# A change to a kernel

A Trainium2 kernel in Tile for eight cores. Each change is traced through the code before it is run; then its result is given, and at the end why.

## The inputs

From the reference program:

~~~python
D_MODEL = 1024
BATCH = 1
SEQ = 512
DEPTH = 2
N_MIXERS = 4
EPS = 1e-6
D_FF = 2816
REL_BUCKETS = 32
REL_MAX_DIST = 2048
REL_HEADS = 8
A_HEADS = 8
A_HEAD_DIM = D_MODEL // A_HEADS
IDX_HEADS = 8
IDX_DIM = 64
TOPK_MAX = 256
Q_BLOCK = 128
A_SPLITS = (D_MODEL, 2 * D_MODEL, 3 * D_MODEL,
            3 * D_MODEL + IDX_HEADS * IDX_DIM,
            3 * D_MODEL + IDX_HEADS * IDX_DIM + IDX_DIM)
A_IN = 3 * D_MODEL + IDX_HEADS * IDX_DIM + IDX_DIM + IDX_HEADS
B_CHUNK = 128
B_HALF = 3 * D_MODEL
B_GROUPS = 8
C_KERNEL = 31
D_PAIRS = ((128, 1), (512, 4), (2048, 16))
D_NGROUPS = len(D_PAIRS)
D_HEADS = 8
D_HEAD_DIM = 64
D_BLOCK = 128
D_SPAN = D_BLOCK * max(dil for _, dil in D_PAIRS)
D_IN = 3 * D_NGROUPS * D_HEADS * D_HEAD_DIM
D_OUT = D_HEADS * D_HEAD_DIM
kernel_name = "hybrid_interleaved_dsa_gmlp_conv_dilated"
_drawn_inputs = setup_float32
def setup_float32(seed: int = 0) -> dict:
    key = jax.random.key(0)
    ks = jax.random.split(key, 32)
    nrm = lambda k, shape, s: jax.random.normal(k, shape, jnp.float32) * s
    nA, nB, nC, nD = n_uses(0), n_uses(1), n_uses(2), n_uses(3)
    D = D_MODEL
    return {
        "x": nrm(ks[0], (BATCH, SEQ, D), 1.0),
        "norm_g": 1.0 + nrm(ks[1], (DEPTH, 3, D), 0.05),
        "final_g": 1.0 + nrm(ks[2], (D,), 0.05),
        "ffn_w_in": nrm(ks[3], (DEPTH, 2, D, 2 * D_FF), D ** -0.5),
        "ffn_w_out": nrm(ks[4], (DEPTH, 2, D_FF, D), D_FF ** -0.5),
        "rel_table": nrm(ks[5], (REL_BUCKETS, REL_HEADS), 0.5),
        "a_w_in": nrm(ks[6], (nA, D, A_IN), D ** -0.5),
        "a_w_out": nrm(ks[7], (nA, D, D), D ** -0.5),
        "b_w_in": nrm(ks[8], (nB, D, 2 * B_HALF), D ** -0.5),
        "b_b_in": nrm(ks[9], (nB, 2 * B_HALF), 0.02),
        "b_ln_g": 1.0 + nrm(ks[10], (nB, B_HALF), 0.05),
        "b_ln_b": nrm(ks[11], (nB, B_HALF), 0.02),
        "b_w_sp": nrm(ks[12], (nB, B_GROUPS, B_CHUNK, B_CHUNK), B_CHUNK ** -0.5),
        "b_b_sp": 1.0 + nrm(ks[13], (nB, B_GROUPS, B_CHUNK), 0.05),
        "b_w_out": nrm(ks[14], (nB, B_HALF, D), B_HALF ** -0.5),
        "c_w_pw1": nrm(ks[15], (nC, D, 2 * D), D ** -0.5),
        "c_b_pw1": nrm(ks[16], (nC, 2 * D), 0.02),
        "c_w_dw": nrm(ks[17], (nC, C_KERNEL, D), C_KERNEL ** -0.5),
        "c_b_dw": nrm(ks[18], (nC, D), 0.02),
        "c_ln_g": 1.0 + nrm(ks[19], (nC, D), 0.05),
        "c_ln_b": nrm(ks[20], (nC, D), 0.02),
        "c_w_pw2": nrm(ks[21], (nC, D, D), D ** -0.5),
        "c_b_pw2": nrm(ks[22], (nC, D), 0.02),
        "d_w_in": nrm(ks[23], (nD, D, D_IN), D ** -0.5),
        "d_w_out": nrm(ks[24], (nD, D_OUT, D), D_OUT ** -0.5),
    }
def setup_float32(seed=0):
    import zlib
    import numpy as np
    out = dict(_drawn_inputs(seed))
    spreads = {}
    factors = {'b_b_in': 3.843, 'b_ln_g': 3.371, 'b_ln_b': 8.0, 'b_b_sp': 3.186}
    for name, (base, spread) in spreads.items():
        noise = np.random.default_rng([zlib.crc32(name.encode()), seed]).standard_normal(out[name].shape)
        drawn = base * np.exp(spread * noise) if base else spread * noise
        out[name] = __import__('jax').numpy.asarray(drawn.astype(out[name].dtype))
    for name, factor in factors.items():
        out[name] = (out[name] * factor).astype(out[name].dtype)
    return out
def setup_inputs():
    return {k: jnp.asarray(v).astype(jnp.bfloat16) for k, v in setup_float32(0).items()}
~~~

## The kernel

This version passes the check below. Parts that the changes do not touch are left out, as marked.

~~~python
import math
import ml_dtypes
import numpy as np
import concourse.bass as bass
from concourse import mybir
AF = mybir.ActivationFunctionType
ALU = mybir.AluOpType
AX = mybir.AxisListType
BF = mybir.dt.bfloat16
F32 = mybir.dt.float32
C8 = ("core_a", "core_b", "hbm")
G = [list(range(8))]
D = 1024
S = 512
T = 128
NCH = S // T
FF = 352
EPS = 1e-6
NEG = -1e30
REPL = -3e38
def input_shard_spec():
    return {
# ... lines 23 to 32 left out
def _bucket(d):
    d = np.maximum(d, 0)
    df = np.maximum(d, 1).astype(np.float32)
    large = 16 + (np.log(df / np.float32(16)) / np.float32(math.log(2048 / 16)) * np.float32(16)).astype(np.int32)
    large = np.minimum(large, 31)
    return np.where(d < 16, d, large)
def _consts():
    bf = ml_dtypes.bfloat16
    ident = np.eye(128, dtype=np.float32)
# ... lines 42 to 62 left out
def kernel(tc, ins, outs):
# ... lines 64 to 66 left out
    c_main = nc.inline_tensor(cmain, name="c_main")
    c_cm = nc.inline_tensor(ccm, name="c_cm")
    scr = nc.dram_tensor("bias_scr", [1, 640], BF)
    pid = nc.sync.partition_id()
    PE, ACT, DVE, POOL = "PE", "ACT", "DVE", "POOL"
    COL = 0.066 / 128
    class Bk:
        def __init__(self, kind):
            self.kind, self.n, self.tile, self.end = kind, 0, None, 0.0
        def __getitem__(self, i):
            return self.tile[i]
    tasks = []
    class Tk:
        def __init__(self, eng, dur, fn, deps=(), pr=5, take=(), rel=(), lat=0.2, nb=0.0, tab=None):
            self.eng, self.dur, self.fn, self.pr, self.lat, self.nb, self.tab = eng, dur, fn, pr, lat, nb, tab
            self.deps = [d for d in deps if d is not None]
            self.take = [take] if isinstance(take, Bk) else list(take)
            self.rel = [rel] if isinstance(rel, Bk) else list(rel)
            for b in self.rel:
                b.n += 1
            self.kids = []
            self.left = len(self.deps)
            self.done = None
            for d in self.deps:
                d.kids.append(self)
            self.idx = len(tasks)
            tasks.append(self)
    from contextlib import ExitStack
    with ExitStack() as es:
# ... lines 96 to 98 left out
        for i in range(6):
            free["f"].append((0.0, pps.tile([128, 512], F32, name=f"bf{i}")))
        for i in range(2):
            free["b"].append((0.0, pps.tile([128, 8, 128], BF, name=f"bb{i}")))
        def sb(name, shape, dt=BF):
            return pool.tile(shape, dt, name=name)
        def per(name, shape, dt=BF):
            return [sb(f"{name}{c}", shape, dt) for c in range(NCH)]
        xin = sb("xin", [128, NCH, D])
        consts = sb("consts", [128, 1152])
        ident = consts[:, 0:128]
# ... lines 110 to 122 left out
        pend = []
        def pace(inst):
            for d in pend.pop(0)[1]():
                tc.add_manual_dep(d.ins, inst.ins.name, mybir.DependencyInfo(mybir.DependencyClass.Sync, mybir.DependencyReason.DATA), reason="load pacing")
        def ensure(tag):
            while any(t == tag for t, _ in pend):
                pend.pop(0)[1]()
        def load_ffn(l, j, later=True):
            w = sb(f"fwi{l}{j}", [128, 8, 2, FF])
            src = ins["ffn_w_in"]
            fw_in[l, j] = w
            wo = sb(f"fwo{l}{j}", [128, 3, D])
            fw_out[l, j] = wo
            srco = ins["ffn_w_out"]
            def piece_in(k):
                s = src[l, j, k * 128:(k + 1) * 128, :].rearrange("p (g f) -> p g f", g=2)
                return [nc.sync.dma_start(out=w[:, k, :, :], in_=s[:, :, bass.ds(pid * FF, FF)])]
            def piece_out(m):
                n = (128, 128, 96)[m]
                return [nc.sync.dma_start(out=wo[0:n, m, :], in_=srco[l, j, m * 128:m * 128 + n, :])]
            if later:
                pend.extend([((l, j), (lambda k=k: piece_in(k))) for k in range(8)] + [((l, j), (lambda m=m: piece_out(m))) for m in range(3)])
            else:
                return piece_in, piece_out
        pin, pout = load_ffn(0, 0, later=False)
        for k in range(8):
            pin(k)
        nc.sync.dma_start(out=xin[:, 1, :], in_=x[0, 128:256, :])
        for m in range(3):
            pout(m)
        for c in range(2, NCH):
            nc.sync.dma_start(out=xin[:, c, :], in_=x[0, c * 128:(c + 1) * 128, :])
        xown = sb("xown", [128, NCH, 128])
        nc.sync.dma_start(out=xown[:], in_=x[0, :, bass.ds(pid * 128, 128)].rearrange("(c p) d -> p c d", p=128))
        for i, (l, k) in enumerate(((0, 1), (0, 2), (1, 0), (1, 1), (1, 2))):
            nc.sync.dma_start(out=rows2[i:i + 1, :], in_=ng[l, k:k + 1, bass.ds(pid * 128, 128)])
        nc.sync.dma_start(out=rows2[5:6, :], in_=ins["final_g"][:].rearrange("(k p) -> k p", p=128))
        nc.sync.dma_start(out=rows2[6:9, :], in_=ins["b_b_in"][0, bass.ds(pid * 384, 384)].rearrange("(k p) -> k p", p=128))
        nc.sync.dma_start(out=rows2[9:12, :], in_=ins["b_ln_g"][0, :].rearrange("(k p) -> k p", p=128))
        nc.sync.dma_start(out=consts[:, 128:1152], in_=c_main[:, 128:1152])
        rel = sb("rel", [33, 1])
        nc.sync.dma_start(out=rel[0:32, :], in_=ins["rel_table"][:, :])
        aw = ins["a_w_in"]
        wix = sb("wix", [128, 8, 584])
        for q in range(4):
            nc.sync.dma_start(out=wix[:, 2 * q:2 * q + 2, :], in_=aw[0, q * 256:(q + 1) * 256, 3072:3656].rearrange("(k p) c -> p k c", p=128))
        cmt = sb("cmt", [128, 256], F32)
        nc.sync.dma_start(out=cmt[:], in_=c_cm[bass.ds(pid * 128, 128), :])
        wqkv = sb("wqkv", [128, 8, 3, 128])
        for i in range(3):
            nc.sync.dma_start(out=wqkv[:, :, i, :], in_=aw[0, :, bass.ds(pid * 128 + i * D, 128)].rearrange("(k p) c -> p k c", p=128))
        wki2 = sb("wki2", [128, 8, 2, 64])
        awo = sb("awo", [128, D])
        pend.append(("a", lambda: [nc.sync.dma_start(out=awo[:], in_=ins["a_w_out"][0, :, :])]))
        load_ffn(0, 1)
        load_ffn(1, 0)
        bw = sb("bw", [128, 8, 2, 384])
        bwo = sb("bwo", [128, 3, D])
        def piece_b(k):
            s = ins["b_w_in"][0, k * 128:(k + 1) * 128, :].rearrange("p (g f) -> p g f", g=2)
            return [nc.sync.dma_start(out=bw[:, k, :, :], in_=s[:, :, bass.ds(pid * 384, 384)])]
# ... lines 184 to 194 left out
        ones = sb("ones", [128, 128])
# ... lines 196 to 198 left out
        onesf = sb("onesf", [128, 256], F32)
        nc.gpsimd.memset(onesf[:], 1.0)
        nc.gpsimd.memset(rel[32:33, :], NEG)
        xm = sb("xm", [128, 8, 64])
        nc.gpsimd.memset(xm[:, :, 48:64], 0.0)
        cols = sb("cols", [128, 32], F32)
        gcol = cols
        xg = per("xg", [128, 8, 128])
        ss = per("ss", [8, 128])
        ssrow = per("ssrow", [1, 128])
        xb = per("xb", [128, 128])
        sq = per("sq", [128, 128])
        part = per("part", [128, 8, 128])
        yy = per("y", [128, 128])
        hh = per("h", [128, 128], F32)
        msc = per("msc", [128, 1], F32)
        rcol = per("rcol", [128, 1], F32)
        rbf = per("rbf", [128, 1])
        Rt = per("R", [128, 128], F32)
# ... lines 218 to 220 left out
        mine = per("mine", [128, 8, 16])
        streams = [f"c{c}" for c in range(NCH)]
        def copy_any(o, i):
            return lambda e: (nc.scalar.activation(o(), i(), AF.Copy) if e == ACT else nc.vector.tensor_copy(o(), i()))
        def mm_seq(out_fn, lst):
            def f():
                for (o, l, r, st, sp) in lst():
                    nc.tensor.matmul(o, l, r, start=st, stop=sp)
            return f
        def pow_task(dst, src, deps, pr=0):
            return Tk(POOL, 0.5, lambda: nc.gpsimd.tensor_tensor(dst, src, mhalf[:], ALU.pow), deps, pr=pr, lat=0.1)
        def stat(c, dep, need_R):
            b = Bk("f")
            t = Tk(PE, 0.03, lambda: nc.tensor.matmul(b[:, 0:1], ss[c][:], ones[0:8, 0:1], start=True, stop=True), [dep], pr=0, take=b)
            t = Tk(DVE, 0.07, lambda: nc.vector.tensor_scalar(msc[c][:], b[:, 0:1], 1.0 / D, EPS, ALU.mult, ALU.add), [t], pr=0, rel=b)
            r = pow_task(rcol[c][:], msc[c][:], [t])
            if not need_R:
                return r, None
            t = Tk(DVE, 0.07, lambda: nc.vector.tensor_copy(rbf[c][:], rcol[c][:]), [r], pr=0)
            b2 = Bk("f")
            t = Tk(PE, 0.066, lambda: nc.tensor.matmul(b2[:, 0:128], rbf[c][:].to_broadcast([128, 128]), ident, start=True, stop=True), [t], pr=0, take=b2)
            t = Tk(ACT, 0.16, lambda: nc.scalar.activation(Rt[c][:], b2[:, 0:128], AF.Copy), [t], pr=0, rel=b2)
            return r, t
        def proj(c, pr, lhs, rhs, kk, deps):
            ev = []
            for half in range(2):
                b = Bk("f")
                ts = []
                for q in range(2):
                    def f(half=half, q=q, b=b):
                        for n in (2 * q, 2 * q + 1):
                            for m, kp in enumerate(kk):
                                nc.tensor.matmul(b[:, n * 128:(n + 1) * 128], lhs(m, kp, half * 4 + n), rhs(m, kp), start=(m == 0), stop=(m == len(kk) - 1))
                    ts.append(Tk(PE, 256 * COL * len(kk), f, deps if q == 0 else [ts[0]], pr=pr - 0.5, take=b if q == 0 else (), lat=0.2 if q else 0.0))
                ev.append(Tk("ANY", 0.5, copy_any(lambda half=half: part[c][:, 4 * half:4 * half + 4, :], lambda b=b: b[:].rearrange("p (a f) -> p a f", a=4)), [ts[1]], pr=1, rel=b))
            def rs():
                with tc.collective(replica_groups=G, shared_outs=[yy[c][:]], shared_ins=[part[c][:]], sems=1, stream=streams[c]) as cc:
                    i = cc.remote_dma_broadcast_einops(yy[c][:], part[c][:], remote_sem=cc.sems[0], reduce="R p S f -> S p f", op=ALU.add)
                    cc.wait_inc(cc.sems[0], i, acquire=[yy[c][:]], acquire_for_writing=[part[c][:]])
            return Tk(POOL, 0.9, rs, ev, pr=1, lat=2.1)
        def pub(c, dep, scale, gi, with_mine=False, extra=()):
            t = Tk(DVE, 0.2, lambda: nc.vector.scalar_tensor_tensor(hh[c][:], yy[c][:], scale, hh[c][:], ALU.mult, ALU.add), [dep, *extra], pr=0, lat=0.15)
            t1 = Tk(ACT, 0.2, lambda: nc.scalar.activation(sq[c][:], hh[c][:], AF.Square), [t], pr=0)
            t2 = Tk(DVE, 0.2, lambda: nc.vector.tensor_scalar(xb[c][:], hh[c][:], gcol[:, gi:gi + 1], None, ALU.mult), [t], pr=0)
            b = Bk("f")
            t3 = Tk(PE, 0.066, lambda: nc.tensor.matmul(b[0:1, 0:128], ones[:, 0:1], sq[c][:], start=True, stop=True), [t1], pr=0, take=b)
            t4 = Tk(ACT, 0.16, lambda: nc.scalar.activation(ssrow[c][:], b[0:1, 0:128], AF.Copy), [t3], pr=0, rel=b)
            def ag():
                so = [xg[c][:], ss[c][:]]
                if with_mine:
                    so.append(mine[c][:])
                with tc.collective(replica_groups=G, shared_outs=so, sems=len(so), stream=streams[c]) as cc:
                    i = cc.remote_dma_broadcast_einops(xg[c][:], xb[c][:], remote_sem=cc.sems[0], repeat="R p f -> S p R f")
                    cc.wait_inc(cc.sems[0], i, acquire=[xg[c][:]])
                    i = cc.remote_dma_broadcast_einops(ss[c][:], ssrow[c][:], remote_sem=cc.sems[1], repeat="R p f -> S (R p) f")
                    cc.wait_inc(cc.sems[1], i, acquire=[ss[c][:]])
                    if with_mine:
                        i = cc.remote_dma_broadcast_einops(mine[c][:], xb[c][:], remote_sem=cc.sems[2], rearrange="R p (S t) -> S p R t")
                        cc.wait_inc(cc.sems[2], i, acquire=[mine[c][:]])
            return Tk(POOL, 0.6, ag, [t2, t4], pr=1, lat=1.4)
        WID = (128, 128, 96)
        def ffn(c, l, j, pr, xdeps, r, gi, xparts=None, **kw):
            w, wo = fw_in[l, j], fw_out[l, j]
            bg, bu = Bk("f"), Bk("f")
            def part_mm(b, gu, k0, k1):
                def f():
                    ensure((l, j))
                    for k in range(k0, k1):
                        nc.tensor.matmul(b[:, 0:FF], xg[c][:, k, :], w[:, k, gu, :], start=(k == 0), stop=(k == 7))
                return f
            last = None
            lt = [None, None]
            steps = [(gu, q) for gu in range(2) for q in range(2)] if xparts is None else [(gu, q) for q in range(2) for gu in range(2)]
            for (gu, q) in steps:
                dd = [last] + (list(xdeps) if last is None else []) + ([xparts[q]] if xparts is not None else [])
                last = Tk(PE, 4 * FF * COL, part_mm(bg if gu == 0 else bu, gu, 4 * q, 4 * q + 4), dd, pr=pr, take=[bg, bu] if last is None else (), lat=0.0)
                lt[gu] = last
            tg = Tk(ACT, 0.42, lambda: nc.scalar.activation(sl[c][:], bg[:, 0:FF], AF.Silu, scale=rcol[c][:]), [lt[0], r], pr=2, rel=bg, nb=0, tab="silu")
            th = Tk(DVE, 0.47, lambda: nc.vector.scalar_tensor_tensor(hid[c][:, 0:FF], bu[:, 0:FF], rcol[c][:], sl[c][:], ALU.mult, ALU.mult), [tg, lt[1], r], pr=2, rel=bu)
            bb = Bk("b")
            def tr():
                for m in range(3):
                    nc.tensor.transpose(bb[0:WID[m], m, :], hid[c][:, m * 128:m * 128 + WID[m]], ident)
            t = Tk(PE, 0.2, tr, [th], pr=1, take=bb)
            def cp(e):
                o2, i2 = hT[c][0:96, 2, :], bb[0:96, 2, :]
                o1, i1 = hT[c][:, 0:2, :], bb[:, 0:2, :]
                if e == ACT:
                    nc.scalar.activation(o1, i1, AF.Copy)
                    return nc.scalar.activation(o2, i2, AF.Copy)
                nc.vector.tensor_copy(o1, i1)
                return nc.vector.tensor_copy(o2, i2)
            t = Tk("ANY", 0.42, cp, [t], pr=1, rel=bb)
            t = proj(c, pr, lambda m, kp, nn: wo[0:kp, m, nn * 128:(nn + 1) * 128], lambda m, kp: hT[c][0:kp, m, :], WID, [t])
            return pub(c, t, 0.5, gi, **kw)
        b0 = Bk("b")
        def g0():
            nc.tensor.transpose(b0[:, 0, 0:8], rows[0:8, :], ident[0:8, 0:8])
        t = Tk(PE, 0.05, g0, [], pr=0, take=b0, nb=2.5)
        tg0 = Tk(DVE, 0.08, lambda: nc.vector.tensor_copy(gcol[:, 0:8], b0[:, 0, 0:8]), [t], pr=0, rel=b0)
        rem = {}
        def block0(c):
            nb = (2.4, 8.4, 11.5, 12.3)[c]
            b = Bk("b")
            def tr(h):
                def f():
                    for k in range(4 * h, 4 * h + 4):
                        nc.tensor.transpose(b[:, k, :], xin[:, c, k * 128:(k + 1) * 128], ident)
                return f
            xp = []
            prev = None
            for h in range(2):
                prev = Tk(PE, 0.3, tr(h), [prev], pr=2, take=b if h == 0 else (), nb=nb)
                xp.append(Tk(DVE, 0.6, lambda h=h: nc.vector.tensor_tensor(xg[c][:, 4 * h:4 * h + 4, :], b[:, 4 * h:4 * h + 4, :], gcol[:, 4 * h:4 * h + 4].unsqueeze(2).to_broadcast([128, 4, 128]), ALU.mult), [prev, tg0], pr=2, rel=b))
            t = Tk(ACT, 1.0, lambda: nc.scalar.activation(part[c][:].rearrange("p a b -> p (a b)"), xin[:, c, :], AF.Square, accum_out=msc[c][:]), [], pr=2, nb=nb)
            t = Tk(DVE, 0.07, lambda: nc.vector.tensor_scalar(msc[c][:], msc[c][:], 1.0 / D, EPS, ALU.mult, ALU.add), [t], pr=1)
            return xp, pow_task(rcol[c][:], msc[c][:], [t])
        b_h = Bk("b")
        def hi_tr():
            for c in range(NCH):
                nc.tensor.transpose(b_h[:, c, :], xown[:, c, :], ident)
            nc.tensor.transpose(b_h[:, 4, 0:12], rows2[0:12, :], ident[0:12, 0:12])
# ... lines 343 to 353 left out
        vv = sb("vv", [128, NCH, 128])
        qT = per("qT", [128, 128])
        QS = 128 ** -0.5
        hank = sb("hank", [128, 512])
        gv = sb("gv", [1, 640])
        bh1, bh2 = Bk("f"), Bk("f")
        def bias_mm():
            nc.tensor.matmul(bh1[0:1, 0:512], rel[:], onehot[:, 0:512], start=True, stop=True)
            nc.tensor.matmul(bh2[0:1, 0:128], rel[:], onehot[:, 512:640], start=True, stop=True)
        t = Tk(PE, 0.35, bias_mm, [], pr=6, take=[bh1, bh2], nb=19.0)
        t1 = Tk(DVE, 0.6, lambda: nc.vector.tensor_copy(gv[:, 0:512], bh1[0:1, 0:512]), [t], pr=6, rel=bh1)
        def bias_fin():
            nc.vector.tensor_copy(gv[:, 512:640], bh2[0:1, 0:128])
            nc.sync.dma_start(out=scr[:, :], in_=gv[:])
            nc.sync.dma_start(out=hank[:], in_=bass.AP(scr, 0, [[1, 128], [1, 512]]))
        t_hank = Tk(DVE, 0.2, bias_fin, [t1], pr=6, rel=bh2, lat=5.0)
        def wki():
            for i in range(2):
                nc.gpsimd.tensor_copy(wki2[:, :, i, :], wix[:, :, 512:576])
        t_wki = Tk(POOL, 1.0, wki, [], pr=6, nb=21.0)
        st_a = [stat(c, ag0[c], True) for c in range(NCH)]
        t_ki, t_q, t_k, t_v = [], [], [], []
        for c in range(NCH):
            r, R = st_a[c]
            b = Bk("f")
            def kimm(c=c, b=b):
                for k in range(8):
                    nc.tensor.matmul(b[:, 0:128], wki2[:, k, :, :].rearrange("p a b -> p (a b)"), xg[c][:, k, :], start=(k == 0), stop=(k == 7))
            t = Tk(PE, 1024 * COL, kimm, [ag0[c], t_wki], pr=1, take=b)
            t_ki.append(Tk(DVE, 0.25, lambda c=c, b=b: nc.vector.tensor_tensor(kiT[:, c * 128:(c + 1) * 128], b[:, 0:128], Rt[c][:], ALU.mult), [t, R], pr=0.5, rel=b))
        for c in range(NCH):
            r, R = st_a[c]
            b = Bk("f")
            def qmm(i, c=c, b=b):
                def f():
                    for k in range(8):
                        if i < 2:
                            nc.tensor.matmul(b[:, i * 128:(i + 1) * 128], wqkv[:, k, i, :], xg[c][:, k, :], start=(k == 0), stop=(k == 7))
                        else:
                            nc.tensor.matmul(b[:, i * 128:(i + 1) * 128], xg[c][:, k, :], wqkv[:, k, 2, :], start=(k == 0), stop=(k == 7))
                return f
            pr = 11 + c * 0.1
            p0 = Tk(PE, 1024 * COL, qmm(0), [ag0[c]], pr=pr, take=b)
            p1 = Tk(PE, 1024 * COL, qmm(1), [p0], pr=pr)
            p2 = Tk(PE, 1024 * COL, qmm(2), [p1], pr=pr)
            t_q.append(Tk(DVE, 0.25, lambda c=c, b=b: nc.vector.scalar_tensor_tensor(qT[c][:], b[:, 0:128], QS, Rt[c][:], ALU.mult, ALU.mult), [p0, R], pr=3, rel=b))
            t_k.append(Tk(DVE, 0.25, lambda c=c, b=b: nc.vector.tensor_tensor(kT[:, c * 128:(c + 1) * 128], b[:, 128:256], Rt[c][:], ALU.mult), [p1, R], pr=3, rel=b))
            t_v.append(Tk(ACT, 0.2, lambda c=c, b=b: nc.scalar.activation(vv[:, c, :], b[:, 256:384], AF.Copy, scale=rcol[c][:]), [p2, r], pr=3, rel=b))
        TP = 0
# ... lines 403 to 409 left out
        L = sb("L", [128, 128], F32)
# ... lines 411 to 416 left out
        rlu = [sb(f"rlu{i}", [128, 512], F32) for i in range(2)]
        bq, bwi = Bk("f"), Bk("f")
        def qimm(t0):
            def f():
                for t in (t0, t0 + 1):
                    for k in range(8):
                        nc.tensor.matmul(bq[:, t * 64:(t + 1) * 64], wix[:, k, t * 128:(t + 1) * 128], xm[:, k, :], start=(k == 0), stop=(k == 7))
            return f
        t = Tk(PE, 1024 * COL, qimm(0), t_xm, pr=TP, take=bq, lat=0)
        t = Tk(PE, 1024 * COL, qimm(2), [t], pr=TP)
        t_qi = Tk(DVE, 0.35, lambda: nc.vector.tensor_copy(qi[:], bq[:, 0:256].rearrange("p (a b) -> p a b", a=4)), [t], pr=TP, rel=bq)
        def wimm():
            for ln in range(2):
                for k in range(8):
                    nc.tensor.matmul(bwi[ln * 64:(ln + 1) * 64, 0:8], xm[:, k, :], wix[:, k, 576:584], start=(k == 0), stop=(k == 7))
        t = Tk(PE, 0.3, wimm, t_xm, pr=TP, take=bwi)
        t_wi = Tk(DVE, 0.08, lambda: nc.vector.tensor_copy(wi[:], bwi[:, 0:8]), [t], pr=TP, rel=bwi)
        heads = (0, 2, 4, 6, 1, 3, 5, 7)
        prev = None
        for hb in range(4):
            b = Bk("f")
            def smm(hb=hb, b=b):
                for u in range(2):
                    hd = heads[hb * 2 + u]
                    o = 64 * (hd % 2)
                    for ln in range(2):
                        nc.tensor.matmul(b[ln * 64:(ln + 1) * 64, u * 256:(u + 1) * 256], qi[o:o + 64, hd // 2, :], kiT[o:o + 64, ln * 256:(ln + 1) * 256], start=True, stop=True)
# ... lines 444 to 454 left out
        def m1():
            nc.vector.tensor_copy(Lb[:], L[64:128, ::-1])
            nc.vector.tensor_tensor(Lb[:], Lb[:], L[0:64, :], ALU.max)
            nc.vector.tensor_reduce(th_[0:64, :], Lb[:], AX.X, ALU.min)
            return nc.vector.tensor_copy(th_[64:128, :], th_[0:64, :])
        def m2():
            nc.vector.tensor_scalar(gt[:], sc[:], th_[:], 0.0, ALU.is_gt, ALU.add, accum_out=cnt[:, 0:1])
            nc.vector.tensor_scalar(eq[:], sc[:], th_[:], 0.0, ALU.is_equal, ALU.add, accum_out=cnt[:, 1:2])
            nc.vector.tensor_copy(c1[:], cnt[64:128, 0:1])
            nc.vector.tensor_tensor_scan(wrk[:], onesf[:], eq[:], 0.0, ALU.mult, ALU.add)
            nc.vector.tensor_tensor(c1[:], c1[:], cnt[0:64, 0:1], ALU.add)
            nc.vector.tensor_scalar(al[0:64, :], c1[:], -1.0, 128.0, ALU.mult, ALU.add)
            nc.vector.tensor_tensor(al[64:128, :], al[0:64, :], cnt[0:64, 1:2], ALU.subtract)
            nc.vector.scalar_tensor_tensor(eq[:], wrk[:], al[:], eq[:], ALU.is_le, ALU.mult)
            return nc.vector.scalar_tensor_tensor(mk[:], gt[:], -1.0, eq[:], ALU.add, ALU.add)
        prev = Tk(DVE, 1.0, m1, [prev], pr=TP, lat=0.13)
        t_mk = Tk(DVE, 3.2, m2, [prev], pr=TP)
        masks = [None] + [sb(f"mask{c}", [128, (c + 1) * 128]) for c in range(1, NCH)]
        t_mask = [None]
        for c in range(1, NCH):
            def mag(c=c):
                mt = masks[c]
                nn = (c + 1) * 128
                with tc.collective(replica_groups=G, shared_outs=[mt[:]], sems=2, stream=streams[c]) as cc:
                    for ln in range(2):
# ... lines 480 to 482 left out
                        r0 = ln * 64 + (c - 1) * 16
                        inc = cc.remote_dma_broadcast_einops(mt[:, ln * 256:ln * 256 + w], mk[r0:r0 + 16, 0:w], remote_sem=cc.sems[ln], repeat="R p f -> S (R p) f")
                        cc.wait_inc(cc.sems[ln], inc, acquire=[mt[:, ln * 256:ln * 256 + w]])
            t_mask.append(Tk(POOL, 0.8, mag, [t_mk], pr=0.5, lat=1.0))
        def attn(c):
            n = (c + 1) * 128
            pr = 12 + c * 0.01
            p, pT, oT = sb(f"p{c}", [128, n]), sb(f"pT{c}", [128, c + 1, 128]), sb(f"oT{c}", [128, 128])
            nm, l_, rl = (sb(f"{q}{c}", [128, 1], F32) for q in ("nm", "l", "rl"))
            b = Bk("f")
            def lg():
                nc.tensor.matmul(b[:, 0:n], qT[c][:], kT[:, 0:n], start=True, stop=False)
                nc.tensor.matmul(b[:, 0:n], anti, hank[:, 512 - n:512], start=False, stop=(c == 0))
                if c > 0:
                    nc.tensor.matmul(b[:, 0:n], bigid, masks[c][:], start=False, stop=True)
            t = Tk(PE, 3 * n * COL, lg, [t_q[c], *t_k[:c + 1], t_hank, t_mask[c]], pr=1.2, take=b)
            t = Tk(DVE, 0.1 + n * 0.001, lambda: nc.vector.tensor_reduce(nm[:], b[:, 0:n], AX.X, ALU.max, negate=True), [t], pr=1)
            t = Tk(ACT, 0.1 + n * 0.001, lambda: nc.scalar.activation(p[:], b[:, 0:n], AF.Exp, bias=nm[:], accum_out=l_[:]), [t], pr=1, rel=b, tab="exp")
            def nrm():
                nc.vector.reciprocal(rl[:], l_[:])
                return nc.vector.tensor_scalar(p[:], p[:], rl[:], None, ALU.mult)
            t = Tk(DVE, 0.25 + n * 0.0005, nrm, [t], pr=1)
            bb = Bk("b")
            def tr():
                for q in range(c + 1):
                    nc.tensor.transpose(bb[:, q, :], p[:, q * 128:(q + 1) * 128], ident)
            t = Tk(PE, 0.066 * (c + 1), tr, [t], pr=1, take=bb)
            t = Tk("ANY", 0.1 + n * 0.0008, copy_any(lambda: pT[:], lambda: bb[:, 0:c + 1, :]), [t], pr=1, rel=bb)
            b2 = Bk("f")
            def pv():
                for q in range(c + 1):
                    nc.tensor.matmul(b2[:, 0:128], vv[:, q, :], pT[:, q, :], start=(q == 0), stop=(q == c))
            t = Tk(PE, 0.066 * (c + 1), pv, [t, *t_v[:c + 1]], pr=1, take=b2)
            t = Tk("ANY", 0.2, copy_any(lambda: oT[:], lambda: b2[:, 0:128]), [t], pr=1, rel=b2)
            def lhs(m, kp, nn):
                ensure("a")
                return awo[:, nn * 128:(nn + 1) * 128]
            t = proj(c, pr, lhs, lambda m, kp: oT[:], (128,), [t])
            return pub(c, t, 1.0, 9)
# ... lines 522 to 524 left out
        def wtr():
            ensure("b")
            nc.tensor.transpose(bt[:, 0, :], wsp[:], ident)
# ... lines 528 to 530 left out
        def cbmm():
            for m in range(3):
                nc.tensor.matmul(bcb[:, m * 128:(m + 1) * 128], blnb[:, m * 128:(m + 1) * 128], wspT[:], start=True, stop=False)
                nc.tensor.matmul(bcb[:, m * 128:(m + 1) * 128], ones[0:1, :], bspr[:], start=False, stop=True)
# ... lines 535 to 543 left out
        def mixb(c, pr, ag):
            r, R = stat(c, ag, True)
            b = Bk("f")
            def vmm(k0):
                def f():
                    ensure("b")
                    for k in range(k0, k0 + 4):
                        nc.tensor.matmul(b[:, 0:384], xg[c][:, k, :], bw[:, k, 1, :], start=(k == 0), stop=(k == 7))
                return f
            t = Tk(PE, 4 * 384 * COL, vmm(0), [ag], pr=pr, take=b, lat=0)
            tv = t = Tk(PE, 4 * 384 * COL, vmm(4), [t], pr=pr)
            t = Tk(DVE, 0.5, lambda: nc.vector.scalar_tensor_tensor(vt[c % 2][:], b[:, 0:384], rcol[c][:], bvin[:], ALU.mult, ALU.add), [t, r], pr=1, rel=b)
            t = Tk(ACT, 0.45, lambda: nc.scalar.activation(vgl[c][:], vt[c % 2][:], AF.Gelu_apprx_tanh), [t], pr=1, tab="gelu")
            t = Tk(DVE, 0.47, lambda: nc.vector.bn_stats(st6[c][:], vgl[c][:]), [t], pr=1)
            def ag6():
                with tc.collective(replica_groups=G, shared_outs=[sts[c][:]], sems=1, stream=streams[c]) as cc:
                    i = cc.remote_dma_broadcast_einops(sts[c][:], st6[c][:], remote_sem=cc.sems[0], repeat="R p f -> S p R f")
                    cc.wait_inc(cc.sems[0], i, acquire=[sts[c][:]])
            t_sts = Tk(POOL, 0.8, ag6, [t], pr=1, lat=0.8)
            b2 = Bk("f")
            def umm(m):
                def f():
                    for k in range(8):
                        nc.tensor.matmul(b2[:, m * 128:(m + 1) * 128], bw[:, k, 0, m * 128:(m + 1) * 128], xg[c][:, k, :], start=(k == 0), stop=(k == 7))
                return f
            t = tv
            for m in range(3):
                t = Tk(PE, 1024 * COL, umm(m), [t], pr=pr, take=b2 if m == 0 else (), lat=0 if m < 2 else 0.2)
            ut, yb, vh = hT[c], hT[c], hid[c]
            t = Tk(DVE, 0.5, lambda: nc.vector.tensor_tensor(uf[c % 2][:], b2[:, 0:384].rearrange("p (a f) -> p a f", a=3), Rt[c][:].unsqueeze(1).to_broadcast([128, 3, 128]), ALU.mult), [t, R], pr=2, rel=b2)
# ... lines 574 to 579 left out
            def spm():
                for m in range(3):
                    nc.tensor.matmul(b3[:, m * 128:(m + 1) * 128], vh[:, m * 128:(m + 1) * 128], wspT[:], start=True, stop=True)
# ... lines 583 to 589 left out
        def final(c, ag):
            r, _ = stat(c, ag, False)
            bb = Bk("b")
            def tr():
                for k in range(8):
                    nc.tensor.transpose(bb[:, k, :], xg[c][:, k, :], ident)
            t = Tk(PE, 0.53, tr, [ag], pr=1, take=bb)
            ot = part[c][:].rearrange("p a b -> p (a b)")
            t1 = Tk(DVE, 0.4, lambda: nc.vector.tensor_scalar(ot[:, 0:512], bb[:, 0:4, :].rearrange("p a b -> p (a b)"), rcol[c][:], None, ALU.mult), [t, r], pr=1, rel=bb)
            def fin():
                i = nc.scalar.activation(ot[:, 512:1024], bb[:, 4:8, :].rearrange("p a b -> p (a b)"), AF.Copy, scale=rcol[c][:])
                nc.sync.dma_start(out=out[0, c * 128:(c + 1) * 128, :], in_=ot)
                return i
            Tk(ACT, 0.55, fin, [t, r, t1], pr=1, rel=bb)
        for c in range(NCH):
            ag = attn(c)
            for st, (l, j, gi) in enumerate(((0, 1, 10), (1, 0, 11), None, (1, 1, 13)) if False else ((0, 1, 10), (1, 0, 11), (0, 0, 0), (1, 1, 13))):
# ... lines 607 to 609 left out
                else:
                    r, _ = stat(c, ag, False)
                    ag = ffn(c, l, j, pr, [ag], r, gi)
            final(c, ag)
        def run():
            engs = {PE: 0.0, ACT: 0.0, DVE: 0.0, POOL: 0.0}
            tab = [None]
            ready = [t for t in tasks if t.left == 0]
            next_piece = [17.0]
            last_inst = [None]
            n = 0
            def est(t, e):
                s = max(t.rt, engs[e])
                if t.take:
                    need = {}
                    for b in t.take:
                        need[b.kind] = need.get(b.kind, 0) + 1
                    for k, q in need.items():
                        if len(free[k]) < q:
                            return None
                        s = max(s, sorted(z for z, _ in free[k])[q - 1])
                return s
            for t in ready:
                t.rt = t.nb
            while ready:
# ... lines 635 to 651 left out
                for b in t.take:
                    lst = sorted(free[b.kind], key=lambda q: q[0])
                    z, b.tile = lst[0]
                    free[b.kind] = lst[1:]
                if pend and s >= next_piece[0] and last_inst[0] is not None:
                    pace(last_inst[0])
                    next_piece[0] = s + 1.1
                inst = t.fn(e) if t.eng == "ANY" else t.fn()
                if inst is not None and e in (ACT, DVE):
                    last_inst[0] = inst
                if t.tab and e == ACT:
                    tab[0] = t.tab
                engs[e] = end
                t.done = end
                for b in t.rel:
                    b.n -= 1
                    b.end = max(b.end, end)
                    if b.n == 0:
                        free[b.kind].append((b.end + 0.2, b.tile))
                ready.remove(t)
                n += 1
# ... lines 673 to 682 left out
~~~

## The check

Each version is built for the chip and then run in the instruction-level simulator with its race detector on. The run must end, and the outputs must be finite and agree with the reference within bounds. A version can fail by a data race, a semaphore race, a deadlock, NaN or inf, wrong values, a read of memory that it has not written, or a refusal by the build. The simulator fills memory that was never written with NaN and refuses most reads of bytes that still belong to an earlier tile. Tile gives a tile its slot at its first write; tiles of one tag take their slots in the order in which the code first writes them, while other ready work may be reordered; a deadlock over slots is found when the kernel is built.

## Change 1, to the kernel above

~~~diff
--- before.py
+++ after.py
@@ -77,7 +77,8 @@
             return self.tile[i]
     tasks = []
     class Tk:
-        def __init__(self, eng, dur, fn, deps=(), pr=5, take=(), rel=(), lat=0.2, nb=0.0, tab=None):
+        def __init__(self, eng, dur, fn, deps=(), pr=5, take=(), rel=(), lat=0.2, nb=0.0, tab=None, pre=0.0, xfer=0.0):
+            self.pre, self.xfer = pre, xfer
             self.eng, self.dur, self.fn, self.pr, self.lat, self.nb, self.tab = eng, dur, fn, pr, lat, nb, tab
             self.deps = [d for d in deps if d is not None]
             self.take = [take] if isinstance(take, Bk) else list(take)
@@ -145,9 +146,9 @@
             else:
                 return piece_in, piece_out
         pin, pout = load_ffn(0, 0, later=False)
+        nc.sync.dma_start(out=xin[:, 1, :], in_=x[0, 128:256, :])
         for k in range(8):
             pin(k)
-        nc.sync.dma_start(out=xin[:, 1, :], in_=x[0, 128:256, :])
         for m in range(3):
             pout(m)
         for c in range(2, NCH):
@@ -159,20 +160,22 @@
         nc.sync.dma_start(out=rows2[5:6, :], in_=ins["final_g"][:].rearrange("(k p) -> k p", p=128))
         nc.sync.dma_start(out=rows2[6:9, :], in_=ins["b_b_in"][0, bass.ds(pid * 384, 384)].rearrange("(k p) -> k p", p=128))
         nc.sync.dma_start(out=rows2[9:12, :], in_=ins["b_ln_g"][0, :].rearrange("(k p) -> k p", p=128))
-        nc.sync.dma_start(out=consts[:, 128:1152], in_=c_main[:, 128:1152])
         rel = sb("rel", [33, 1])
-        nc.sync.dma_start(out=rel[0:32, :], in_=ins["rel_table"][:, :])
         aw = ins["a_w_in"]
         wix = sb("wix", [128, 8, 584])
+        wki2 = sb("wki2", [128, 8, 2, 64])
+        nc.sync.dma_start(out=wki2[:, :, 0, :], in_=aw[0, :, 3584:3648].rearrange("(k p) c -> p k c", p=128))
+        cmt = sb("cmt", [128, 256], F32)
+        wqkv = sb("wqkv", [128, 8, 3, 128])
+        awo = sb("awo", [128, D])
+        for i in range(3):
+            for q in range(2):
+                pend.append(("qkv", lambda i=i, q=q: [nc.sync.dma_start(out=wqkv[:, 4 * q:4 * q + 4, i, :], in_=aw[0, q * 512:(q + 1) * 512, bass.ds(pid * 128 + i * D, 128)].rearrange("(k p) c -> p k c", p=128))]))
+        pend.append(("bias", lambda: [nc.sync.dma_start(out=consts[:, 128:1152], in_=c_main[:, 128:1152]),
+                                      nc.sync.dma_start(out=rel[0:32, :], in_=ins["rel_table"][:, :])]))
         for q in range(4):
-            nc.sync.dma_start(out=wix[:, 2 * q:2 * q + 2, :], in_=aw[0, q * 256:(q + 1) * 256, 3072:3656].rearrange("(k p) c -> p k c", p=128))
-        cmt = sb("cmt", [128, 256], F32)
-        nc.sync.dma_start(out=cmt[:], in_=c_cm[bass.ds(pid * 128, 128), :])
-        wqkv = sb("wqkv", [128, 8, 3, 128])
-        for i in range(3):
-            nc.sync.dma_start(out=wqkv[:, :, i, :], in_=aw[0, :, bass.ds(pid * 128 + i * D, 128)].rearrange("(k p) c -> p k c", p=128))
-        wki2 = sb("wki2", [128, 8, 2, 64])
-        awo = sb("awo", [128, D])
+            pend.append(("ix", lambda q=q: [nc.sync.dma_start(out=wix[:, 2 * q:2 * q + 2, :], in_=aw[0, q * 256:(q + 1) * 256, 3072:3656].rearrange("(k p) c -> p k c", p=128))]))
+        pend.append(("ix", lambda: [nc.sync.dma_start(out=cmt[:], in_=c_cm[bass.ds(pid * 128, 128), :])]))
         pend.append(("a", lambda: [nc.sync.dma_start(out=awo[:], in_=ins["a_w_out"][0, :, :])]))
         load_ffn(0, 1)
         load_ffn(1, 0)
@@ -203,10 +206,12 @@
         nc.gpsimd.memset(xm[:, :, 48:64], 0.0)
         cols = sb("cols", [128, 32], F32)
         gcol = cols
-        xg = per("xg", [128, 8, 128])
-        ss = per("ss", [8, 128])
-        ssrow = per("ssrow", [1, 128])
-        xb = per("xb", [128, 128])
+        XW = 130
+        xg = per("xg", [128, 8, XW])
+        xb = per("xb", [128, XW])
+        for c in range(NCH):
+            nc.gpsimd.memset(xb[c][:, 128:130], 0.0)
+        junk8 = per("junk8", [128, 8], F32)
         sq = per("sq", [128, 128])
         part = per("part", [128, 8, 128])
         yy = per("y", [128, 128])
@@ -230,9 +235,9 @@
         def pow_task(dst, src, deps, pr=0):
             return Tk(POOL, 0.5, lambda: nc.gpsimd.tensor_tensor(dst, src, mhalf[:], ALU.pow), deps, pr=pr, lat=0.1)
         def stat(c, dep, need_R):
-            b = Bk("f")
-            t = Tk(PE, 0.03, lambda: nc.tensor.matmul(b[:, 0:1], ss[c][:], ones[0:8, 0:1], start=True, stop=True), [dep], pr=0, take=b)
-            t = Tk(DVE, 0.07, lambda: nc.vector.tensor_scalar(msc[c][:], b[:, 0:1], 1.0 / D, EPS, ALU.mult, ALU.add), [t], pr=0, rel=b)
+            def ms():
+                return nc.vector.tensor_scalar(junk8[c][:], xg[c][:, :, 128], 1.0 / D, EPS / 8, ALU.mult, ALU.add, accum_out=msc[c][:])
+            t = Tk(DVE, 0.07, ms, [dep], pr=0)
             r = pow_task(rcol[c][:], msc[c][:], [t])
             if not need_R:
                 return r, None
@@ -257,27 +262,25 @@
                 with tc.collective(replica_groups=G, shared_outs=[yy[c][:]], shared_ins=[part[c][:]], sems=1, stream=streams[c]) as cc:
                     i = cc.remote_dma_broadcast_einops(yy[c][:], part[c][:], remote_sem=cc.sems[0], reduce="R p S f -> S p f", op=ALU.add)
                     cc.wait_inc(cc.sems[0], i, acquire=[yy[c][:]], acquire_for_writing=[part[c][:]])
-            return Tk(POOL, 0.9, rs, ev, pr=1, lat=2.1)
+            return Tk(POOL, 0.75, rs, ev, pr=1, lat=0.4, xfer=1.46)
         def pub(c, dep, scale, gi, with_mine=False, extra=()):
             t = Tk(DVE, 0.2, lambda: nc.vector.scalar_tensor_tensor(hh[c][:], yy[c][:], scale, hh[c][:], ALU.mult, ALU.add), [dep, *extra], pr=0, lat=0.15)
             t1 = Tk(ACT, 0.2, lambda: nc.scalar.activation(sq[c][:], hh[c][:], AF.Square), [t], pr=0)
-            t2 = Tk(DVE, 0.2, lambda: nc.vector.tensor_scalar(xb[c][:], hh[c][:], gcol[:, gi:gi + 1], None, ALU.mult), [t], pr=0)
+            t2 = Tk(DVE, 0.2, lambda: nc.vector.tensor_scalar(xb[c][:, 0:128], hh[c][:], gcol[:, gi:gi + 1], None, ALU.mult), [t], pr=0)
             b = Bk("f")
-            t3 = Tk(PE, 0.066, lambda: nc.tensor.matmul(b[0:1, 0:128], ones[:, 0:1], sq[c][:], start=True, stop=True), [t1], pr=0, take=b)
-            t4 = Tk(ACT, 0.16, lambda: nc.scalar.activation(ssrow[c][:], b[0:1, 0:128], AF.Copy), [t3], pr=0, rel=b)
+            t3 = Tk(PE, 0.03, lambda: nc.tensor.matmul(b[:, 0:1], sq[c][:], ones[:, 0:1], start=True, stop=True), [t1], pr=0, take=b)
+            t4 = Tk("ANY", 0.08, copy_any(lambda: xb[c][:, 128:129], lambda: b[:, 0:1]), [t3], pr=0, rel=b)
             def ag():
-                so = [xg[c][:], ss[c][:]]
+                so = [xg[c][:]]
                 if with_mine:
                     so.append(mine[c][:])
                 with tc.collective(replica_groups=G, shared_outs=so, sems=len(so), stream=streams[c]) as cc:
                     i = cc.remote_dma_broadcast_einops(xg[c][:], xb[c][:], remote_sem=cc.sems[0], repeat="R p f -> S p R f")
                     cc.wait_inc(cc.sems[0], i, acquire=[xg[c][:]])
-                    i = cc.remote_dma_broadcast_einops(ss[c][:], ssrow[c][:], remote_sem=cc.sems[1], repeat="R p f -> S (R p) f")
-                    cc.wait_inc(cc.sems[1], i, acquire=[ss[c][:]])
                     if with_mine:
-                        i = cc.remote_dma_broadcast_einops(mine[c][:], xb[c][:], remote_sem=cc.sems[2], rearrange="R p (S t) -> S p R t")
-                        cc.wait_inc(cc.sems[2], i, acquire=[mine[c][:]])
-            return Tk(POOL, 0.6, ag, [t2, t4], pr=1, lat=1.4)
+                        i = cc.remote_dma_broadcast_einops(mine[c][:], xb[c][:, 0:128], remote_sem=cc.sems[1], rearrange="R p (S t) -> S p R t")
+                        cc.wait_inc(cc.sems[1], i, acquire=[mine[c][:]])
+            return Tk(POOL, 0.1, ag, [t2, t4], pr=1, lat=0.4, pre=0.75, xfer=0.75)
         WID = (128, 128, 96)
         def ffn(c, l, j, pr, xdeps, r, gi, xparts=None, **kw):
             w, wo = fw_in[l, j], fw_out[l, j]
@@ -286,7 +289,7 @@
                 def f():
                     ensure((l, j))
                     for k in range(k0, k1):
-                        nc.tensor.matmul(b[:, 0:FF], xg[c][:, k, :], w[:, k, gu, :], start=(k == 0), stop=(k == 7))
+                        nc.tensor.matmul(b[:, 0:FF], xg[c][:, k, 0:128], w[:, k, gu, :], start=(k == 0), stop=(k == 7))
                 return f
             last = None
             lt = [None, None]
@@ -313,6 +316,11 @@
             t = Tk("ANY", 0.42, cp, [t], pr=1, rel=bb)
             t = proj(c, pr, lambda m, kp, nn: wo[0:kp, m, nn * 128:(nn + 1) * 128], lambda m, kp: hT[c][0:kp, m, :], WID, [t])
             return pub(c, t, 0.5, gi, **kw)
+        wb = Bk("f")
+        def warm():
+            for _ in range(24):
+                nc.tensor.matmul(wb[:, 0:128], ones[:], ones[:], start=True, stop=True)
+        Tk(PE, 2.2, warm, [], pr=9, take=wb, rel=wb)
         b0 = Bk("b")
         def g0():
             nc.tensor.transpose(b0[:, 0, 0:8], rows[0:8, :], ident[0:8, 0:8])
@@ -320,7 +328,7 @@
         tg0 = Tk(DVE, 0.08, lambda: nc.vector.tensor_copy(gcol[:, 0:8], b0[:, 0, 0:8]), [t], pr=0, rel=b0)
         rem = {}
         def block0(c):
-            nb = (2.4, 8.4, 11.5, 12.3)[c]
+            nb = (2.4, 3.2, 10.5, 11.3)[c]
             b = Bk("b")
             def tr(h):
                 def f():
@@ -331,7 +339,7 @@
             prev = None
             for h in range(2):
                 prev = Tk(PE, 0.3, tr(h), [prev], pr=2, take=b if h == 0 else (), nb=nb)
-                xp.append(Tk(DVE, 0.6, lambda h=h: nc.vector.tensor_tensor(xg[c][:, 4 * h:4 * h + 4, :], b[:, 4 * h:4 * h + 4, :], gcol[:, 4 * h:4 * h + 4].unsqueeze(2).to_broadcast([128, 4, 128]), ALU.mult), [prev, tg0], pr=2, rel=b))
+                xp.append(Tk(DVE, 0.6, lambda h=h: nc.vector.tensor_tensor(xg[c][:, 4 * h:4 * h + 4, 0:128], b[:, 4 * h:4 * h + 4, :], gcol[:, 4 * h:4 * h + 4].unsqueeze(2).to_broadcast([128, 4, 128]), ALU.mult), [prev, tg0], pr=2, rel=b))
             t = Tk(ACT, 1.0, lambda: nc.scalar.activation(part[c][:].rearrange("p a b -> p (a b)"), xin[:, c, :], AF.Square, accum_out=msc[c][:]), [], pr=2, nb=nb)
             t = Tk(DVE, 0.07, lambda: nc.vector.tensor_scalar(msc[c][:], msc[c][:], 1.0 / D, EPS, ALU.mult, ALU.add), [t], pr=1)
             return xp, pow_task(rcol[c][:], msc[c][:], [t])
@@ -358,9 +366,10 @@
         gv = sb("gv", [1, 640])
         bh1, bh2 = Bk("f"), Bk("f")
         def bias_mm():
+            ensure("bias")
             nc.tensor.matmul(bh1[0:1, 0:512], rel[:], onehot[:, 0:512], start=True, stop=True)
             nc.tensor.matmul(bh2[0:1, 0:128], rel[:], onehot[:, 512:640], start=True, stop=True)
-        t = Tk(PE, 0.35, bias_mm, [], pr=6, take=[bh1, bh2], nb=19.0)
+        t = Tk(PE, 0.35, bias_mm, [], pr=6, take=[bh1, bh2], nb=26.0)
         t1 = Tk(DVE, 0.6, lambda: nc.vector.tensor_copy(gv[:, 0:512], bh1[0:1, 0:512]), [t], pr=6, rel=bh1)
         def bias_fin():
             nc.vector.tensor_copy(gv[:, 512:640], bh2[0:1, 0:128])
@@ -368,9 +377,8 @@
             nc.sync.dma_start(out=hank[:], in_=bass.AP(scr, 0, [[1, 128], [1, 512]]))
         t_hank = Tk(DVE, 0.2, bias_fin, [t1], pr=6, rel=bh2, lat=5.0)
         def wki():
-            for i in range(2):
-                nc.gpsimd.tensor_copy(wki2[:, :, i, :], wix[:, :, 512:576])
-        t_wki = Tk(POOL, 1.0, wki, [], pr=6, nb=21.0)
+            nc.gpsimd.tensor_copy(wki2[:, :, 1, :], wki2[:, :, 0, :])
+        t_wki = Tk(POOL, 0.55, wki, [], pr=6, nb=14.0)
         st_a = [stat(c, ag0[c], True) for c in range(NCH)]
         t_ki, t_q, t_k, t_v = [], [], [], []
         for c in range(NCH):
@@ -378,7 +386,7 @@
             b = Bk("f")
             def kimm(c=c, b=b):
                 for k in range(8):
-                    nc.tensor.matmul(b[:, 0:128], wki2[:, k, :, :].rearrange("p a b -> p (a b)"), xg[c][:, k, :], start=(k == 0), stop=(k == 7))
+                    nc.tensor.matmul(b[:, 0:128], wki2[:, k, :, :].rearrange("p a b -> p (a b)"), xg[c][:, k, 0:128], start=(k == 0), stop=(k == 7))
             t = Tk(PE, 1024 * COL, kimm, [ag0[c], t_wki], pr=1, take=b)
             t_ki.append(Tk(DVE, 0.25, lambda c=c, b=b: nc.vector.tensor_tensor(kiT[:, c * 128:(c + 1) * 128], b[:, 0:128], Rt[c][:], ALU.mult), [t, R], pr=0.5, rel=b))
         for c in range(NCH):
@@ -386,11 +394,12 @@
             b = Bk("f")
             def qmm(i, c=c, b=b):
                 def f():
+                    ensure("qkv")
                     for k in range(8):
                         if i < 2:
-                            nc.tensor.matmul(b[:, i * 128:(i + 1) * 128], wqkv[:, k, i, :], xg[c][:, k, :], start=(k == 0), stop=(k == 7))
+                            nc.tensor.matmul(b[:, i * 128:(i + 1) * 128], wqkv[:, k, i, :], xg[c][:, k, 0:128], start=(k == 0), stop=(k == 7))
                         else:
-                            nc.tensor.matmul(b[:, i * 128:(i + 1) * 128], xg[c][:, k, :], wqkv[:, k, 2, :], start=(k == 0), stop=(k == 7))
+                            nc.tensor.matmul(b[:, i * 128:(i + 1) * 128], xg[c][:, k, 0:128], wqkv[:, k, 2, :], start=(k == 0), stop=(k == 7))
                 return f
             pr = 11 + c * 0.1
             p0 = Tk(PE, 1024 * COL, qmm(0), [ag0[c]], pr=pr, take=b)
@@ -418,6 +427,7 @@
         bq, bwi = Bk("f"), Bk("f")
         def qimm(t0):
             def f():
+                ensure("ix")
                 for t in (t0, t0 + 1):
                     for k in range(8):
                         nc.tensor.matmul(bq[:, t * 64:(t + 1) * 64], wix[:, k, t * 128:(t + 1) * 128], xm[:, k, :], start=(k == 0), stop=(k == 7))
@@ -426,6 +436,7 @@
         t = Tk(PE, 1024 * COL, qimm(2), [t], pr=TP)
         t_qi = Tk(DVE, 0.35, lambda: nc.vector.tensor_copy(qi[:], bq[:, 0:256].rearrange("p (a b) -> p a b", a=4)), [t], pr=TP, rel=bq)
         def wimm():
+            ensure("ix")
             for ln in range(2):
                 for k in range(8):
                     nc.tensor.matmul(bwi[ln * 64:(ln + 1) * 64, 0:8], xm[:, k, :], wix[:, k, 576:584], start=(k == 0), stop=(k == 7))
@@ -483,7 +494,7 @@
                         r0 = ln * 64 + (c - 1) * 16
                         inc = cc.remote_dma_broadcast_einops(mt[:, ln * 256:ln * 256 + w], mk[r0:r0 + 16, 0:w], remote_sem=cc.sems[ln], repeat="R p f -> S (R p) f")
                         cc.wait_inc(cc.sems[ln], inc, acquire=[mt[:, ln * 256:ln * 256 + w]])
-            t_mask.append(Tk(POOL, 0.8, mag, [t_mk], pr=0.5, lat=1.0))
+            t_mask.append(Tk(POOL, 0.75, mag, [t_mk], pr=0.5, lat=0.4, xfer=0.3))
         def attn(c):
             n = (c + 1) * 128
             pr = 12 + c * 0.01
@@ -548,7 +559,7 @@
                 def f():
                     ensure("b")
                     for k in range(k0, k0 + 4):
-                        nc.tensor.matmul(b[:, 0:384], xg[c][:, k, :], bw[:, k, 1, :], start=(k == 0), stop=(k == 7))
+                        nc.tensor.matmul(b[:, 0:384], xg[c][:, k, 0:128], bw[:, k, 1, :], start=(k == 0), stop=(k == 7))
                 return f
             t = Tk(PE, 4 * 384 * COL, vmm(0), [ag], pr=pr, take=b, lat=0)
             tv = t = Tk(PE, 4 * 384 * COL, vmm(4), [t], pr=pr)
@@ -559,12 +570,12 @@
                 with tc.collective(replica_groups=G, shared_outs=[sts[c][:]], sems=1, stream=streams[c]) as cc:
                     i = cc.remote_dma_broadcast_einops(sts[c][:], st6[c][:], remote_sem=cc.sems[0], repeat="R p f -> S p R f")
                     cc.wait_inc(cc.sems[0], i, acquire=[sts[c][:]])
-            t_sts = Tk(POOL, 0.8, ag6, [t], pr=1, lat=0.8)
+            t_sts = Tk(POOL, 0.75, ag6, [t], pr=1, lat=0.4, xfer=0.07)
             b2 = Bk("f")
             def umm(m):
                 def f():
                     for k in range(8):
-                        nc.tensor.matmul(b2[:, m * 128:(m + 1) * 128], bw[:, k, 0, m * 128:(m + 1) * 128], xg[c][:, k, :], start=(k == 0), stop=(k == 7))
+                        nc.tensor.matmul(b2[:, m * 128:(m + 1) * 128], bw[:, k, 0, m * 128:(m + 1) * 128], xg[c][:, k, 0:128], start=(k == 0), stop=(k == 7))
                 return f
             t = tv
             for m in range(3):
@@ -592,7 +603,7 @@
             bb = Bk("b")
             def tr():
                 for k in range(8):
-                    nc.tensor.transpose(bb[:, k, :], xg[c][:, k, :], ident)
+                    nc.tensor.transpose(bb[:, k, :], xg[c][:, k, 0:128], ident)
             t = Tk(PE, 0.53, tr, [ag], pr=1, take=bb)
             ot = part[c][:].rearrange("p a b -> p (a b)")
             t1 = Tk(DVE, 0.4, lambda: nc.vector.tensor_scalar(ot[:, 0:512], bb[:, 0:4, :].rearrange("p a b -> p (a b)"), rcol[c][:], None, ALU.mult), [t, r], pr=1, rel=bb)
@@ -614,12 +625,13 @@
         def run():
             engs = {PE: 0.0, ACT: 0.0, DVE: 0.0, POOL: 0.0}
             tab = [None]
+            dma_free = [0.0]
             ready = [t for t in tasks if t.left == 0]
-            next_piece = [17.0]
+            next_piece = [10.0]
             last_inst = [None]
             n = 0
             def est(t, e):
-                s = max(t.rt, engs[e])
+                s = max(t.rt, engs[e] + t.pre)
                 if t.take:
                     need = {}
                     for b in t.take:
@@ -656,6 +668,7 @@
                 if pend and s >= next_piece[0] and last_inst[0] is not None:
                     pace(last_inst[0])
                     next_piece[0] = s + 1.1
+                    dma_free[0] = max(dma_free[0], s + 1.5) + 0.55
                 inst = t.fn(e) if t.eng == "ANY" else t.fn()
                 if inst is not None and e in (ACT, DVE):
                     last_inst[0] = inst
@@ -663,6 +676,8 @@
                     tab[0] = t.tab
                 engs[e] = end
                 t.done = end
+                if t.xfer:
+                    dma_free[0] = t.done = max(dma_free[0], end + 0.4) + t.xfer
                 for b in t.rel:
                     b.n -= 1
                     b.end = max(b.end, end)
~~~

### Trace

1. Hunks in order.
   - `Tk` gains `pre` and `xfer` (plain Python numbers).
   - The DMA of `xin[:, 1, :]` goes ahead of the `pin(k)` loads.
   - The loads of `consts[:, 128:1152]`, `rel`, `wix`, `cmt` and `wqkv` go to `pend` under tags "bias", "ix" and "qkv"; `wki2[:, :, 0, :]` gets its own DMA.
   - `xg` becomes [128, 8, 130] and `xb` [128, 130]; `ss` and `ssrow` go; `junk8` and a memset of `xb[c][:, 128:130]` come.
   - `stat` loses its PE matmul and bank and becomes a DVE `tensor_scalar` with `accum_out`.
   - `pub`: the matmul operands swap, the copy goes into `xb[:, 128:129]`, and one broadcast and one semaphore go.
   - Readers of `xg` get the slice `0:128`.
   - `warm` is added: 24 matmuls into a "f" bank.
   - `ensure` calls come in `bias_mm`, `qmm`, `qimm` and `wimm`; `wki` copies half 0 to half 1.
   - Timing numbers in `run` and in several tasks change.

2. `xin[:, 1, :]` is moved among DMAs that write other tiles. Its readers, `tr(h)` and the Square for c=1, are emitted later by `run()`. No byte changes owner.

3. `wki2`: the source is `aw[0, :, 3584:3648]`, 64 columns, rearranged to [128, 8, 64]; the destination `wki2[:, :, 0, :]` is [128, 8, 64]. Formerly `wix` columns 512:576 were used, and 3072 + 512 = 3584, so the values are the same. `wki` writes half 1 from half 0 on GpSimd, SBUF to SBUF on the same partitions, and `kimm` depends on `t_wki`. Both halves are written before the read.

4. Is `wqkv` complete before `qmm`? For i = 0..2 and q = 0..1 the pieces fill k 0:4 and 4:8 from rows 0:512 and 512:1024, columns `pid*128 + i*D`, which is the old range in two parts. `i=i, q=q` binds the loop values. `ensure("qkv")` pops from the front until no such tag remains, so all six DMAs are traced before the first matmul. Closed.

5. Does anything read `consts[:, 128:1152]` or `rel` before the "bias" piece? Visible readers are `onehot` in `bias_mm`, and `anti` and `bigid` in `lg`. `bias_mm` starts with `ensure("bias")`; `lg` has `t_hank` in its deps, which follows `t1` and `bias_mm`. `rel[32:33]` is set by `nc.gpsimd.memset` and rows 0:32 by the DMA: disjoint partitions, both traced before the matmul. The slicing of `consts` into names is in left-out lines, so any other reader is not judged.

6. `wix` is read by `qimm` and `wimm`, each opening with `ensure("ix")`. With the `wki` reader gone, no visible reader is uncovered. `cmt` is the last "ix" entry, so the first `ensure("ix")` brings it in too; its reader is in left-out lines. Score matmuls take `qi`, which comes after `qimm`.

7. Can the paced loads close a cycle? `pace` ties a DMA to `last_inst`, an ACT or DVE instruction already traced. That instruction can depend only on earlier trace entries, and so not on this DMA or one after it. Starting at 10.0 in place of 17.0 keeps that direction. "bias" returns two DMAs in a list and `pace` loops over the list. No cycle.

8. Layout of the new statistic. `hh` and `sq` are [feature, token], since `xg` slices serve as the stationary operand with features on partitions. The Trainium skill gives a matmul as `lhsT.T @ rhs`: `sq[c][:]` (128 x 128) with `ones[:, 0:1]` gives [token, 1], this core's 128-feature sum of squares. `copy_any` puts it in `xb[c][:, 128:129]`, so partition p holds token p. The broadcast "R p f -> S p R f" gives `xg[p, R, 128]` = rank R's partial for token p. Summing 8 ranks along the free axis gives the total for token p, the same [128, 1] orientation that the old `ss` matmul produced. The old path also rounded partials to bf16, since `ssrow` and `ss` had the default BF, so precision does not fall.

9. Does `accum_out` give sum/D + EPS? `m2` already uses op0 and `ALU.add` with `accum_out` and treats the result as a count, so the accumulator adds. With EPS/8 added on each of 8 elements the total is EPS; were the second scalar applied only once, the result would be sum/D + 1.25e-7. With mean squares near 1 or above, both agree within any sensible bound. `junk8` is F32 [128, 8] and `msc` F32 [128, 1]; the strided input `xg[c][:, :, 128]` steps 130 elements along one partition. It is legal for VectorE.

10. Unwritten bytes: is `xb` column 129 sent without a write? The memset covers 128:130; column 128 is later overwritten by `t4` and column 129 stays 0. `t2` writes 0:128. All 130 columns have a writer before `ag`, which depends on `[t2, t4]`. `block0` writes only `xg[..., 0:128]`, leaving 128:130 unwritten, but its rcol comes from `xin` through `msc`, and the first FFN reads `xg[c][:, k, 0:128]`. `stat` runs first on `ag0[c]`, after the broadcast filled all of `xg`. Closed by the dep `[dep]` in `ms`.

11. Semaphores in `ag`: `so` has 1 or 2 entries and `sems=len(so)`; the `xg` broadcast uses `sems[0]`, `mine` uses `sems[1]`. No index 2 remains. Each wait has its own increment value `i`. The removed `ss` wait goes with its only reader. `mine` takes `xb[c][:, 0:128]`: (S t) = 8 x 16, matching [128, 8, 16].

12. `xg` reuse: a new broadcast overwrites columns that `stat` and the matmuls read. `xg` is still in `shared_outs`, and the new DVE read in `ms` is an ordinary tracked access of that tile, as the matmul reads are. Writes to `xb` by DVE and by ACT or DVE touch disjoint bytes and both precede `ag`.

13. Other `xg` readers: `part_mm`, `kimm`, `qmm`, `vmm`, `umm` and `final` all get `0:128`. Row starts are k*260 bytes, a multiple of 2 as the Trainium skill requires for bf16. Readers in left-out parts of `mixb` cannot be judged.

14. `warm`: `ones` is [128, 128] bf16 and the output is 128 fp32 columns of one bank, each matmul with start and stop. The bank holds finite data that nobody reads, then returns to `free["f"]`; the next taker starts with `start=True`. Whether `ones` is memset in left-out lines is not shown, but `pub` already reads it. The TensorE queue writes in order, as the Trainium skill states for MATMULs.

15. Bank pressure: `stat` needs one "f" bank less, `pub` as many as before, `warm` one that is freed at once. `kimm` and `qmm` hold banks while waiting for R, and R needs a bank itself; its priority 0 is unchanged and the statistic ahead of it now needs none. A starvation would need six holders before any R, with chunks arriving apart. The selection loop is partly left out, but nothing printed shows it.

16. Space: `xg` grows by 32 bytes a chunk and `xb` by 4, while `ss` and `ssrow` are gone. `pre` and `xfer` alter only the modelled schedule, which depends on no core id, so all eight cores emit the same collective order.

17. Weighing: no fault stands. The riskiest new access is `ms` reading `xg[c][:, :, 128]`; `t4` in the deps of `ag` and `acquire=[xg[c][:]]` close it. Left-over doubt lies in left-out readers of `consts` and `cmt` and in the bank schedule. The forecast is a pass.

Verdict before the run: it passes the check (chance of passing: 83 in 100).

### Result

The version passed the check.

## Why change 1 passed

A near version produced NaN or inf:

~~~text
concourse.bass_interp.WorkerFailure: Worker process crashed during simulation: 2 (exit code 1), 8 (exit code 1)
Worker 2 raised bass_rust.NonfiniteError: xb0_176 has 1 nan elements, 0.006009615384615385%
(The other workers' errors are in this exception's `raised`, and on stderr.)
~~~

From that version to this one:

~~~diff
--- before.py
+++ after.py
@@ -210,4 +210,6 @@
         xg = per("xg", [128, 8, XW])
         xb = per("xb", [128, XW])
+        for c in range(NCH):
+            nc.gpsimd.memset(xb[c][:, 128:130], 0.0)
         junk8 = per("junk8", [128, 8], F32)
         sq = per("sq", [128, 128])
@@ -235,6 +237,5 @@
         def stat(c, dep, need_R):
             def ms():
-                v = xg[c][:].rearrange("p a b -> p (a b)").bitcast(F32).rearrange("p (a b) -> p a b", b=XW // 2)[:, :, XW // 2 - 1]
-                return nc.vector.tensor_scalar(junk8[c][:], v, 1.0 / D, EPS / 8, ALU.mult, ALU.add, accum_out=msc[c][:])
+                return nc.vector.tensor_scalar(junk8[c][:], xg[c][:, :, 128], 1.0 / D, EPS / 8, ALU.mult, ALU.add, accum_out=msc[c][:])
             t = Tk(DVE, 0.07, ms, [dep], pr=0)
             r = pow_task(rcol[c][:], msc[c][:], [t])
@@ -269,5 +270,5 @@
             b = Bk("f")
             t3 = Tk(PE, 0.03, lambda: nc.tensor.matmul(b[:, 0:1], sq[c][:], ones[:, 0:1], start=True, stop=True), [t1], pr=0, take=b)
-            t4 = Tk("ANY", 0.08, copy_any(lambda: xb[c][:, 128:130].bitcast(F32), lambda: b[:, 0:1]), [t3], pr=0, rel=b)
+            t4 = Tk("ANY", 0.08, copy_any(lambda: xb[c][:, 128:129], lambda: b[:, 0:1]), [t3], pr=0, rel=b)
             def ag():
                 so = [xg[c][:]]
~~~

The easiest place to break is the pair of columns 128:130 of `xb[c]`, which the broadcast sends with the payload. `t4` writes column 128 as an ordinary bf16 number, `xb[c][:, 128:129]`. The memset of `xb[c][:, 128:130]` gives column 129 a value that nothing else writes. `stat` reads `xg[c][:, :, 128]` as bf16, and `ag` waits for both `t2` and `t4`.

The near version stored an fp32 sum across both columns through `xb[c][:, 128:130].bitcast(F32)`. Its message gives one NaN in 0.006009615384615385% of `xb0_176`, which is 1 in 16640 = 128 × 130, so the tile was counted in bf16 elements. Both columns had been written. So one half of one fp32 word formed a bf16 NaN pattern, very likely the low half, whose bits are arbitrary mantissa. The message names no instruction; the broadcast that reads `xb` as bf16 is the likely place.

The deciding rule, which fits the message: the simulator judges the finiteness of what is sent in the dtype in which the broadcast reads it, here bf16. Without the memset, the bf16 version would send column 129 unwritten (not run). The broadcast only moves bytes and the near `stat` read them back as fp32, so that NaN need not have been an error on a chip (not run).

The trace in hindsight. The forecast was right. Step 10 bears on it: it gave all 130 columns a writer before `ag` and kept column 129 at 0. The near version also wrote all 130 columns, so it is the bf16 store that tells the two apart, and no step asked whether each sent element is finite as bf16. Step 8 added that the statistic is a bf16 partial in the right orientation, no coarser than the old `ss` path.

Step 11 has the sizes right but the axis wrong in "(S t) = 8 x 16, matching [128, 8, 16]": in "R p (S t) -> S p R t" S picks the receiver, and the 8 in `mine` is R, with t = 16.

Steps 5, 6, 13, 14 and 15 left doubts on unprinted readers of `consts` and `cmt`, unprinted `xg` readers, the memset of `ones` and the bank schedule; the pass settles them for the simulator. Step 9 left open whether EPS/8 is added once or 8 times; the pass does not tell which.

To carry over. When a statistic is packed into spare columns of a tile that a broadcast sends, check that every sent column is written and that each element is finite in the dtype in which the broadcast reads the tile, not only in the dtype of a bitcast view that wrote it.
